# A change to a kernel

A Trainium2 kernel in Tile. Each change is traced through the code before it is run; then its result is given, and at the end why.

## The inputs

From the reference program:

~~~python
D_MODEL = 1024
BATCH = 1
SEQ = 512
DEPTH = 2
HEAD_DIM = 64
MIX_WIDTH = D_MODEL
ATT_Q_HEADS = (MIX_WIDTH // 2) // HEAD_DIM
ATT_KV_HEADS = 2
ATT_GROUP = ATT_Q_HEADS // ATT_KV_HEADS
ATT_WIDTH = ATT_Q_HEADS * HEAD_DIM
ATT_KV_WIDTH = ATT_KV_HEADS * HEAD_DIM
WINDOW = 128
BLOCK = 128
RWKV_HEADS = (MIX_WIDTH // 4) // HEAD_DIM
RWKV_WIDTH = RWKV_HEADS * HEAD_DIM
DECAY_LORA = 64
ICLR_LORA = 64
GATE_LORA = 128
RWKV_GN_EPS = 64e-5
CONV_WIDTH = MIX_WIDTH - ATT_WIDTH - RWKV_WIDTH
CONV_K = 3
ATT_PROJ_WIDTH = ATT_WIDTH + 2 * ATT_KV_WIDTH
RWKV_SIZES = (RWKV_WIDTH, RWKV_WIDTH, RWKV_WIDTH, DECAY_LORA, ICLR_LORA, GATE_LORA)
RWKV_PROJ_WIDTH = 3 * RWKV_WIDTH + DECAY_LORA + ICLR_LORA + GATE_LORA
CONV_PROJ_WIDTH = 3 * CONV_WIDTH
PROJ_WIDTH = ATT_PROJ_WIDTH + RWKV_PROJ_WIDTH + CONV_PROJ_WIDTH
D_FF = 2816
N_MOD = 9
EPS = 1e-6
kernel_name = "hymba_style_hybrid_swa_rwkv7_shortconv_macaron_adaln"
_drawn_inputs = setup_inputs
def setup_inputs(seed: int = 0) -> dict:
    key = jax.random.key(seed)
    ks = iter(jax.random.split(key, 32))
    nrm = lambda shape, s: jax.random.normal(next(ks), shape, jnp.float32) * s
    L, D = DEPTH, D_MODEL
    return {
        'x': nrm((BATCH, SEQ, D), 1.0),
        'c': nrm((BATCH, D), 1.0),
        'w_ada': nrm((L, D, N_MOD * D), 0.1 * D ** -0.5),
        'b_ada': nrm((L, N_MOD * D), 0.01),
        'g_ffn1': 1.0 + nrm((L, D), 0.05),
        'w_ffn1_in': nrm((L, D, 2 * D_FF), D ** -0.5),
        'w_ffn1_out': nrm((L, D_FF, D), D_FF ** -0.5),
        'g_mix': 1.0 + nrm((L, D), 0.05),
        'w_mix_in': nrm((L, D, PROJ_WIDTH), D ** -0.5),
        'w_mix_out': nrm((L, MIX_WIDTH, D), MIX_WIDTH ** -0.5),
        'att_q_gain': 1.0 + nrm((L, HEAD_DIM), 0.05),
        'att_k_gain': 1.0 + nrm((L, HEAD_DIM), 0.05),
        'att_sinks': nrm((L, ATT_Q_HEADS), 1.0),
        'rwkv_mu': jax.random.uniform(next(ks), (L, RWKV_PROJ_WIDTH), jnp.float32),
        'rwkv_w0': jax.random.uniform(next(ks), (L, RWKV_WIDTH), jnp.float32, -6.0, -1.0),
        'rwkv_w_w2': nrm((L, DECAY_LORA, RWKV_WIDTH), 0.1 * DECAY_LORA ** -0.5),
        'rwkv_a0': nrm((L, RWKV_WIDTH), 0.1),
        'rwkv_a_w2': nrm((L, ICLR_LORA, RWKV_WIDTH), 0.1 * ICLR_LORA ** -0.5),
        'rwkv_g_w2': nrm((L, GATE_LORA, RWKV_WIDTH), GATE_LORA ** -0.5),
        'rwkv_k_k': 1.0 + nrm((L, RWKV_WIDTH), 0.1),
        'rwkv_k_a': 1.0 + nrm((L, RWKV_WIDTH), 0.1),
        'rwkv_r_k': nrm((L, RWKV_HEADS, HEAD_DIM), 0.1),
        'rwkv_gn_w': 1.0 + nrm((L, RWKV_WIDTH), 0.05),
        'rwkv_gn_b': nrm((L, RWKV_WIDTH), 0.01),
        'conv_w': nrm((L, CONV_K, CONV_WIDTH), CONV_K ** -0.5),
        'g_ffn2': 1.0 + nrm((L, D), 0.05),
        'w_ffn2_in': nrm((L, D, 2 * D_FF), D ** -0.5),
        'w_ffn2_out': nrm((L, D_FF, D), D_FF ** -0.5),
    }
def setup_inputs(seed=0):
    import zlib
    import numpy as np
    out = dict(_drawn_inputs(seed))
    spreads = {}
    factors = {'att_q_gain': 6.777,
     'att_k_gain': 7.327,
     'att_sinks': 12.419,
     'rwkv_w_w2': 8.0,
     'rwkv_a0': 3.526,
     'rwkv_a_w2': 3.645,
     'rwkv_gn_w': 3.338,
     'rwkv_gn_b': 8.0}
    for name, (base, spread) in spreads.items():
        noise = np.random.default_rng([zlib.crc32(name.encode()), seed]).standard_normal(out[name].shape)
        drawn = base * np.exp(spread * noise) if base else spread * noise
        out[name] = __import__('jax').numpy.asarray(drawn.astype(out[name].dtype))
    for name, factor in factors.items():
        out[name] = (out[name] * factor).astype(out[name].dtype)
    return out
~~~

## The kernel

This version passes the check below. Parts that the changes do not touch are left out, as marked.

~~~python
import math
from contextlib import ExitStack, contextmanager, nullcontext
import concourse.bass as bass
import concourse.tile as tile
from concourse import mybir
from concourse._compat import with_exitstack
F32 = mybir.dt.float32
F32R = mybir.dt.float32r
I32 = mybir.dt.int32
AF = mybir.ActivationFunctionType
ALU = mybir.AluOpType
AXL = mybir.AxisListType
ORDER = mybir.DependencyInfo(mybir.DependencyClass.Sync, mybir.DependencyReason.DATA)
P = 128
D = 1024
T = 512
L = 2
KD = D // P
# ... lines 19 to 22 left out
NB = T // P
CH = 64
NC = T // CH
HB = math.exp(-0.5) / 2
BASE = 16
QE = False
TILES = ("key", "value", "q0", "q1", "q2", "q3", "lo", "k0", "r0", "v0", "c0", "u0", "o0", "k1", "r1", "v1", "gate", "c1", "u1", "o1")
STEPS = ("c0","w1","S00","x0","w1","C00","x1","c1","w1",4,"q0","q1",4,"q2","q3","D01","x2","x3","T0",4,"q4","q5","D02","x4","x5",4,"q6","q7",2,"T1",2,"u","D03","v","x6","x7","D11",2,"r","S10",1,"a0","a1","C10",1,"n0","n1","a2","l0","a3","l1","n2","n3",2,"S12","a4","l2","a5","l3",2,"C12","S13","n4","n5","a6","l4","a7","l5",2,"C13","n6","n7",1,"l6","l7",1)
PAD = 26
# ... lines 32 to 43 stand in the diff
    for name, w in spec:
        cols[name] = (n, n + w)
        n += w
    return cols, n
PAR, NPAR = _columns((
# ... lines 49 to 57 left out
def trunk_kernel(ctx, tc, ins, out, layers=L, phases=("ffn1", "mix", "ffn2")):
# ... lines 59 to 63 left out
    wp = ctx.enter_context(tc.tile_pool(name="wp", bufs=3))
# ... lines 65 to 69 left out
    dram = ctx.enter_context(tc.tile_pool(name="dram", bufs=1, space=bass.MemoryType.DRAM))
    tt, stt, ts = nc.vector.tensor_tensor, nc.vector.scalar_tensor_tensor, nc.vector.tensor_scalar
    act, mm = nc.scalar.activation, nc.tensor.matmul
    def E(name="e", dt=F32):
        return sp.tile([P, T], dt, name=name, tag="e", bufs=4)
    BANKS = ("mm", "r0", "r1", "x")
    turn = [0]
    def psum(shape, name, tag="x"):
        return ps.tile(shape, F32, name=name, tag=tag, bufs=2)
    def psmm(tags=("mm",)):
        turn[0] += 1
        return psum([P, T], "ps_mm", tags[turn[0] % len(tags)])
    def mm3(acc, w, k, x, sl, start, stop):
        wH, wL, xH, xL = w[0][:, k], w[1][:, k], x[0][:, sl], x[1][:, sl]
        mm(acc, wH, xH, start=start, stop=False)
        mm(acc, wH, xL, start=False, stop=False)
        mm(acc, wL, xH, start=False, stop=stop)
    def mm6(acc, w, k, x, start, stop):
        for n, (a, b) in enumerate(((0, 0), (0, 1), (1, 0))):
            for sl in HALVES:
                mm(acc[:, sl], w[a][:, k], x[b][:, sl], start=start and n == 0 and sl is HALVES[0], stop=stop and n == 2, skip_group_check=True)
    def split(hi, lo, src):
        nc.scalar.copy(hi, src)
        return nc.vector.tensor_sub(lo, src, hi.bitcast(F32))
# ... lines 94 to 97 left out
    HALVES = (slice(0, T // 2), slice(T // 2, T))
# ... lines 99 to 112 left out
    nc.scalar.copy(ones_r, ones_f)
    ones = ones_r.bitcast(F32)
# ... lines 115 to 137 left out
    def ada_dot(out_, w, crep):
        stt(w, w, 1.0, crep, ALU.mult, ALU.mult, accum_out=out_)
    silu_c = []
    def ada_plan(plan, bufs, crow):
# ... lines 142 to 151 left out
        def dot(p, behind=None):
            n = done[0]
            if n == len(last) or last[n][0] != p:
                return
            l, i, k = last[n][2]
            if (l, i) not in mod:
                mod[l, i] = const.tile([P, KD], F32, name=f"mod{l}_{i}")
            k0 = begun.setdefault((l, i), k)
            with tc.issue_after(behind.ins) if behind else nullcontext():
                ada_dot(mod[l, i][:, k : k + 1], rows[n], crow[0])
                if k == KD - 1 or n == len(last) - 1:
                    v = mod[l, i][:, k0 : k + 1]
                    tt(v, v, prm(l, "b_ada")[:, i * KD + k0 : i * KD + k + 1], ALU.add)
            done[0] += 1
            load(p)
        return load, dot
    def new_ss():
        return sp.tile([P, T], F32, name="ss", tag="ss")
    def add_ss(ss, i, sl=ALL):
        if ss is None:
            return
        if i == 0:
            act(ss[:, sl], h[0][:, sl], AF.Square)
        else:
            sq = square(i, sl)
            tt(ss[:, sl], ss[:, sl], sq, ALU.add)
    def square(i, sl):
        sq = E("sq")[:, sl]
        act(sq, h[i][:, sl], AF.Square)
        return sq
    def norm(l, g, ish, isc, ss, whole_=False):
        hn = [rows_of(k, ("hnH", "hnL")) for k in range(KD)]
        gm = small_.tile([P, KD], F32, name="gmod", tag="gmod")
# ... lines 185 to 194 stand in the diff
            rstd[sl.start] = r
        def spread(sl):
            r, pt = rstd[sl.start], psum([P, T // 2], "ps_rstd", "r0" if sl.start and not whole_ else "x")
            for b in range(2):
                mm(pt[:, b * P : (b + 1) * P], r[:, b : b + 1].to_broadcast([P, P]), cst("ident"), start=True, stop=True)
            rstd[sl.start] = pt
        queue = []
        def apply(sl, ks):
            for i in ks:
# ... lines 204 to 206 left out
                queue.append((i, sl, t, sh, act(a, t, AF.Identity, bias=sh)))
                if len(queue) > 1:
                    low()
        def low():
            i, sl, t, sh, a = queue.pop(0)
            return a, stt(hn[i][1][:, sl], t, sh, hn[i][0][:, sl].bitcast(F32), ALU.add, ALU.subtract)
        return hn, scale, stats, spread, apply, low
# ... lines 214 to 224 stand in the diff
    def behind_all(marks):
        with ExitStack() as stack:
            for m in marks:
                stack.enter_context(tc.issue_after(m.ins))
            yield
    def projector(srcs, hn, tags, pts=None, ahead=0, ready=None):
        ws, marks = ready or ([], ())
        def fetch(n):
            with behind_all(marks):
                ws.extend(load_w(s) for s in srcs[len(ws) : n])
        if pts is None:
            pts = [psum([P, T], "ps_mm", tag) for tag in ("mm", "mm", "r1")]
            first_, second_ = lead[0]
            lead[0] = HALVES
            for sl in (first_, second_):
                for k in range(KD):
                    for w, pt in zip(ws, pts):
                        mm3(pt[:, sl], w, k, hn[k], sl, k == 0 and sl is first_, k == KD - 1 and sl is second_)
                    yield
        else:
            ws.extend(None for _ in pts)
            fetch(len(pts) + 2)
        n0 = len(pts)
        fetch(n0 + ahead)
        yield from pts
# ... lines 250 to 256 stand in the diff
            yield pt
    def residual(pt, i, gate, ss, sl=ALL):
        done = stt(h[i][:, sl], pt, gate[:, i : i + 1], h[i][:, sl], ALU.mult, ALU.add)
        add_ss(ss, i, sl)
        return done
    def last_residual(pt, i, gate, ss, sl):
        residual(pt, i, gate, None, sl)
        return None if ss is None else square(i, sl)
    HAND = {mybir.EngineType.DVE, mybir.EngineType.Activation}
    def close(tiles, gate, ss, steps, raws):
        stats, spread, apply, low, ahead = steps
        lo_, hi_ = HALVES
        def run(pt, seq, sl, first, at=()):
            for n, (w, k, x) in enumerate(seq):
                mm3(pt, w, k, x, sl, first and n == 0, n == len(seq) - 1)
                for m, f in at:
                    if m == n:
                        f()
        def half(i, pt, sl):
            return last_residual(pt, i, gate, ss, sl)
        def into_ss(sq, sl):
            if sq is not None:
                tt(ss[:, sl], ss[:, sl], sq, ALU.add)
# ... lines 280 to 294 stand in the diff
            into_ss(sq, hi_)
            pt = bank()
# ... lines 297 to 304 stand in the diff
            ahead(3, raws[1])
            apply(hi_, range(4, KD))
            return low()
    def ffn(l, w_in, w_pair, w_s, hn, im, ss, upcoming, then, ready, first=None, late=None):
        H2 = T // 2
        NP = NF // 2
        NU = (NP + 1) // 2
        lo_, hi_ = HALVES
        with tc.tile_pool(name="act", bufs=1) as ap_:
            com = {n: tuple(ap_.tile([P, 4, H2], F32R, name=x, tag="com", bufs=8) for x in ("comH", "comL")) for n in ("P1", "P2", "T3", "T4")}
            ap_.tile([P, (512 - GAP) // 4], F32, name="gap", tag="gap")
            R = [ap_.tile([P, 2, 2, T], F32, name="raw", tag="raw", bufs=NU) for _ in range(NU)]
            spare = [R[-2][:, 0], R[-2][:, 1], R[-1][:, 0], R[-1][:, 1]]
            flat = lambda x: x.rearrange("p i t -> p (i t)")
            n_first = 4 if first else 2
            tiles = (t for t in projector([w_in[l, j, g] for j in range(2 * n_first) for g in range(2)], hn, BANKS[:3], first, 1, ready) if t is not None)
            waiting, done, after, low = [], [None], [None], [None]
            def queue_behind(*marks):
                return behind_all([m for m in marks if m])
            def hl(w):
                pair = tuple(wp.tile([P, KD, P], F32R, name=x, tag=x, bufs=4) for x in ("wH", "wL"))
                low[0] = split(*pair, w)
                return pair
            order = {}
            def raw(src, tag=None, name=None, after_=None):
                w = (ap_.tile if tag else wp.tile)([P, KD, P], F32, name=tag or "wraw", tag=tag or "wraw", bufs=1 if tag else 2)
                with queue_behind(after[0], order.get(after_)):
                    order[name] = nc.sync.dma_start(w, src)
                return w
            def corner(X):
                return tt(X[:, 0, hi_], X[:, 1, hi_], X[:, 0, hi_], ALU.subtract)
            sums = {}
            def whole(n):
                for m, k in enumerate((2 * n, 2 * n + 4)):
# ... lines 339 to 345 stand in the diff
                    x1, x2, y = spare[2 * n], spare[2 * n + 1], q[:, 2 * n : 2 * n + 2]
                    if name == "P1":
                        tt(y, x1[:, :, lo_], x1[:, :, hi_], ALU.subtract)
                    elif name == "P2":
                        stt(y, x2[:, :, hi_], -1.0, sums["P1"][:, 2 * n : 2 * n + 2], ALU.mult, ALU.subtract)
                    elif name == "T3":
                        tt(y, x2[:, :, hi_], x1[:, :, hi_], ALU.subtract)
                    else:
                        stt(y, y, -1.0, x2[:, :, lo_], ALU.mult, ALU.subtract)
                split(*com[name], q)
            P1, P2, T3, T4 = ([tuple(t[:, k] for t in com[n]) for k in range(4)] for n in ("P1", "P2", "T3", "T4"))
            B11, B21, B22 = ([tuple(t[:, sl] for t in hn[k0 + k]) for k in range(4)] for k0, sl in ((0, lo_), (4, lo_), (4, hi_)))
            def prod(pt, w, x, start, parts=(0, 1)):
                for i in parts:
                    for k in range(4):
                        wH, wL = (t[:, 4 * i + k] for t in w)
                        mm(pt[:, i], wH, x[k][0], start=start and i + k == 0, stop=False, skip_group_check=True)
                        mm(pt[:, i], wH, x[k][1], start=False, stop=False, skip_group_check=True)
                        last = mm(pt[:, i], wL, x[k][0], start=False, stop=k == 3, skip_group_check=True)
# ... lines 365 to 368 left out
            load_rows, dot_ = ada_plan(list(DOTS[l, im].items()), [flat(R[n // 2][:, n % 2]) for n in range(4, 4 + 8)], crow)
            def begin_rows():
                crow.append(ap_.tile([P, D], F32, name="crow", tag="crep", bufs=1))
                nc.sync.dma_start(crow[0], silu_c[0])
            def dots(behind, p):
                dot_(p, behind)
            def pair_in(p):
                load_rows(p)
                A = lambda g, kh: w_pair[l, p, g, kh]
                turns = ("r0", "r1") if p % 2 else ("r1", "r0")
                pD, pF, pG = (psum([P, 2, H2], n, t) for n, t in zip(("ps_d", "ps_f", "ps_g"), ("mm",) + turns))
# ... lines 380 to 382 left out
                S = raw(A(1, 0), ("sum0", "sum1")[p % 2], after_="a00")
# ... lines 384 to 386 left out
                prod(pF, S_, P1, True)
                up = half_("up")
                taken = nc.scalar.copy(up, pF)
                a00 = raw(A(0, 0), ("first", "third")[p % 2], "a00")
                prod(pD, hl(a00), B11, True)
                s1 = half_("s1") if alone else pG
                copied = nc.scalar.copy(s1, pD)
# ... lines 394 to 398 left out
                if alone:
                    a01 = raw(A(0, 1))
# ... lines 401 to 405 left out
                dots(done[0], p)
                with queue_behind(taken if alone else None):
                    second = hl(S)
                with queue_behind(front if alone else None):
                    middle = prod(pD, second, P2, False)
                s2 = half_("s2")
                order["s2"] = nc.scalar.copy(s2, pD)
# ... lines 413 to 415 left out
                else:
                    a01 = raw(A(0, 1))
# ... lines 418 to 424 left out
                dots(mark, p)
# ... lines 426 to 430 left out
                dots(mark, p)
                third = hl(a00)
                prod(pD, third, T3, False)
                mark = tt(up, pD, up, ALU.add)
                dots(mark, p)
                tt(X[:, :, hi_], up, s2, ALU.mult)
                mark = corner(X)
                dots(mark, p)
                def rest(between=None):
                    prod(pD, hl(raw(A(1, 1))), T4, False)
                    if between:
                        between()
                    return tt(X[:, :, lo_], gate, pD, ALU.mult)
                waiting.append(rest)
# ... lines 445 to 448 left out
            def sum_of(u):
                n, src = 4 * size[u], [w_s[l, 1, kh, :, tall[u]].rearrange("p k m c -> p (k m) c") for kh in range(2)]
                if u < 5:
                    S_[u] = ap_.tile([P, KD, P], F32, name="sum", tag=("sum1", "third", "crep", "first", "sum0")[u], bufs=1)
                else:
                    S_[u] = hnp.tile([P, 4, P], F32, name="rowk", tag="hn")
                queued(nc.sync, S_[u][:, :n], src[0])
                queued(nc.gpsimd, S_[u][:, :n], src[1], accum_op=ALU.add)
                ready_["S", u] = [S_[u][:, :n]]
            def out_product(rest):
# ... lines 459 to 504 left out
                            w = ap_.tile([P, KD, P], F32, name="sum", tag=("sum1", "third", "crep", "first", "sum0")[u], bufs=1)
# ... lines 506 to 517 left out
                def weights(name, u):
                    if name == "A3" and u > 1:
                        w = ap_.tile([P, 2, KD, P], F32R, name="wHL", tag="raw", bufs=NU)
                        pair = (w[:, 0], w[:, 1])
                    elif name == "A3":
                        pair = tuple(ap_.tile([P, KD, P], F32R, name=x, tag="com", bufs=8) for x in ("wH", "wL"))
                    else:
                        pair = tuple(wp.tile([P, KD, P], F32R, name=x, tag=x, bufs=4) for x in ("wH", "wL"))
                    at = 0
# ... lines 527 to 533 left out
                def parts(u):
                    return (R[u][:, : size[u], i, sl] for i in range(2) for sl in (lo_, hi_))
                def halves(name, u):
# ... lines 537 to 543 left out
                    src = {"a": a, "b": b, "c": c, "d": d}.get(name)
                    if src is None:
                        src = E("xsum").rearrange("p (i t) -> p i t", i=2)[:, : size[u]]
# ... lines 547 to 573 left out
                def run(q, us, ms):
                    pt, start = plan[q][2:4]
                    for m in ms:
                        for u in us:
                            (wH, wL), x = ready_[q, u]
                            for k in range(size[u]):
                                for n, (w, y) in enumerate(((wH, 0), (wH, 1), (wL, 0))):
                                    mm(pt[m // 2][:, m % 2], w[:, 4 * k + m], x[:, y, k], start=start and u + k + n + m % 2 == 0, stop=u == NU - 1 and n == 2, skip_group_check=True)
                def finish(q, ms):
                    pt = plan[q][2]
                    for half, sl, ends in plan[q][4]:
                        for m in ms:
                            i = 4 * half + m
                            marks[0] = stt(h[i][:, sl], pt[m // 2][:, m % 2], cg[:, i : i + 1], h[i][:, sl], ALU.mult, ALU.add)
                            if ends and ss is None:
                                queued(nc.sync, out[i, :, sl], h[i][:, sl])
                            elif ends:
                                add_ss(ss, i, sl)
# ... lines 592 to 595 left out
                rest(begin_loads)
                if ss is not None:
                    act(E("none")[:, :1], R[-1][:, 0, 0, :1], AF.Sqrt, bias=vals["eps"], scale=0.0)
                def unit(t):
                    q, u = units[t]
                    if q in (5, 6) and u >= NU - 2:
                        if u == NU - 1:
                            for g in range(2):
                                for m in (2 * g, 2 * g + 1):
                                    run(q, (NU - 2, NU - 1), (m,))
                                    if q == 6:
                                        yield m
                                if q == 5:
                                    nc.scalar.copy(pG[g], pD[g])
                    else:
                        run(q, (u,), range(4))
                        if q == 0 and u == NU - 1:
                            for g in range(2):
                                nc.scalar.copy(pG[g], pD[g])
                end = 6 * NU
                def step(t):
# ... lines 617 to 620 left out
                    if q == 4 and u:
                        a, d, b, c = parts(u - 1)
                        tt(b, a, b, ALU.subtract)
                    if q == 5 and not u:
                        a, d, b, c = parts(NU - 1)
# ... lines 626 to 630 left out
                if ss is None:
# ... lines 632 to 640 left out
                stats, spread, apply, low_, ahead = then()
                silu = im == 6
                def update(q, ms):
                    pt = plan[q][2]
                    half, sl, _ = plan[q][4][0]
                    for m in ms:
                        i = 4 * half + m
# ... lines 648 to 650 left out
                def total(sqs, sl):
                    for sq in sqs:
                        tt(ss[:, sl], ss[:, sl], sq, ALU.add)
# ... lines 654 to 656 left out
                with tc.manual_schedule(engines=HAND):
                    load("W", 1)
                    prepare(end - 2)
                    ahead(0, early[0], True)
                    prepare(end - 1)
                    ahead(1, early[1], True)
# ... lines 663 to 666 left out
                    sqs = squares(hi_, range(4))
                    total(sqs, hi_)
                    nothing(end)
                    ahead(2, early[2], True)
                    prepare(end + 1)
                    nothing(end + 1)
                    stats(hi_)
# ... lines 674 to 676 left out
                    spread(hi_)
                    prepare(end + 3)
                    nothing(end + 3)
                    nothing(end + 4)
                    apply(hi_, range(4))
                    for n, m in enumerate(unit(len(units) - 1)):
                        update(6, (m,))
# ... lines 684 to 691 stand in the diff
                    spread(lo_)
                    apply(lo_, range(KD))
                    ahead(3, early[3], True)
                    lead[0] = (hi_, lo_)
                    low_()
                    return ()
            when = dict(zip((9, 11, 12, 13, 14, 15) if first else range(6), (0, 1, "P1", "P2", "T3", "T4")))
            beside = lambda m: m in when and (combine if type(when[m]) is str else whole)(when[m])
            for p in range(NP):
                if p < n_first:
                    X = R[p // 2][:, p % 2]
                    for i in range(2):
                        j = 2 * p + i
                        pg = next(tiles)
                        beside(2 * j)
                        pu = next(tiles)
                        if j == 1 and not first:
                            load_rows(1)
# ... lines 710 to 715 stand in the diff
                            up = E("up")
                            tt(s, pg, rstd, ALU.mult)
                            act(s, s, AF.Silu, bias=bias[:, 2 * j : 2 * j + 1])
                            stt(up, pu, -1.0, rstd, ALU.mult, ALU.mult)
                            mark = stt(X[:, i], up, bias[:, 2 * j + 1 : 2 * j + 2], s, ALU.subtract, ALU.mult)
# ... lines 721 to 726 left out
                        if first:
                            for _ in range(5 - i if p == 1 else 3):
                                dots(mark, p)
# ... lines 730 to 736 left out
    def mix(l, hn, ss, mp, then, ready):
# ... lines 738 to 740 left out
        def pair(name):
# ... lines 742 to 752 left out
        def headsum(src, name, tag="x"):
            pt = psum([P, T], name, tag)
            mm(pt, cst("bones"), src, start=True, stop=True)
            return pt
        def behind(m, other):
            if other is not None:
                tc.add_manual_dep(m.ins, other.ins.name, ORDER, reason="neighbours on the array run together")
        chunks = lambda t: t.rearrange("p (c t) -> p c t", t=CH)
# ... lines 761 to 768 left out
        got = {}
        def shifted(pt, j, z):
            act(z, pt, AF.Copy, scale=got["om"][:, j : j + 1])
            got["moved"] = stt(z[:, 1:], pt[:, : T - 1], mu[:, j : j + 1], z[:, 1:], ALU.mult, ALU.add)
            return z
        def products():
            tiles = projector([wi[l, n] for n in range(20)], hn, ("mm",), ready=ready)
            later = []
            def tile_():
                pt = None
                while pt is None:
                    pt = next(tiles)
                    if pt is None:
# ... lines 782 to 792 left out
            got.update(om=om, w0h=w0h, a0h=a0h)
            qr = mp.tile([P, 4, T], F32, name="qr", tag="qr")
            rq = small("rq", NB * 8)
            got.update(qr=qr, rq=rq)
            sqs, yc, conv, seen = [], [], {}, set()
            into = {"r": r_, "k": k_, "v": v_}
            own = [U(1, n, [P, D]) for n in ("crow", "wada", "wada", "wada")]
# ... lines 800 to 805 stand in the diff
                kind, q = name[0], int(name[1]) if name[1:].isdigit() else None
                if name == "key":
                    sq = EA("ksq")
                    act(sq, pt, AF.Square)
                    kt = A("kt")
                    nc.scalar.copy(kt, pt)
                    got["kt"] = kt
                    def scale_key(sq, kt):
                        pk = headsum(sq, "ps_ks")
                        rk = EA("rk")
                        act(rk, pk, AF.Sqrt, bias=vals["eps"], scale=1.0 / CH)
                        nc.vector.reciprocal(rk, rk)
                        stt(kt, kt, gqk, rk, ALU.mult, ALU.mult)
                    later.append([2, lambda sq=sq, kt=kt: scale_key(sq, kt)])
                elif name == "value":
                    vr = EA("vr")
                    nc.scalar.copy(vr, pt)
                    yield
                    pv = psum([P, NB, P], "ps_vt")
                    for b in range(NB):
                        nc.tensor.transpose(pv[:, b], vr[:, b * P : (b + 1) * P], cst("ident"))
                    got["V"] = blocks(A("V"))
                    nc.scalar.copy(got["V"], pv)
                elif kind == "q":
                    nc.scalar.copy(qr[:, q], pt)
                    got["moved"] = lows[0]
# ... lines 832 to 837 stand in the diff
                            for i in range(4):
# ... lines 839 to 850 stand in the diff
                elif kind in into:
                    into[kind][q] = shifted(pt, {"r": 0, "k": 2, "v": 4}[kind] + q, S(q, kind))
                elif name == "gate":
                    gd = shifted(pt, 7, mp.tile([P, T], F32, name="gd", tag="gd"))
                    act(gd, gd, AF.Tanh, scale=0.5)
                    ts(gd, gd, 0.5, 0.5, ALU.mult, ALU.add)
                    got["gd"] = gd
                elif kind == "c":
                    cc = EA("conv_c")
                    nc.scalar.copy(cc, pt)
# ... lines 861 to 865 left out
                    ts(cv, u, cwp[:, 4 + q : 5 + q], None, ALU.mult)
                    stt(cv[:, 1:], u[:, : T - 1], cwp[:, 2 + q : 3 + q], cv[:, 1:], ALU.mult, ALU.add)
                    stt(cv[:, 2:], u[:, : T - 2], cwp[:, q : q + 1], cv[:, 2:], ALU.mult, ALU.add)
                    conv[q] = cv
                else:
# ... lines 871 to 878 stand in the diff
                    if seen >= {"lo", f"k{q}", f"r{q}", f"v{q}"}:
                        done.add(f"rwkv{q}")
            xs = [pair(f"y{k}") for k in range(6)]
            for k in (4, 5):
                split(*xs[k], yc[k - 4])
# ... lines 884 to 888 left out
            got["xs"] = xs
            for i in range(KD - 2):
                w = load_w(wo1[l, i, :, :6], 6)
                pt = psmm()
# ... lines 893 to 897 left out
            for i in (6, 7):
                hl = tuple(mp.tile([P, KD, P], F32R, name=x, tag="u0", bufs=4) for x in ("wH", "wL"))
                last.append((i, load_w(wo1[l, i], KD, None, hl), psmm()))
            got["last"] = last
            for i, w, pt in last:
                for n, k in enumerate((4, 0, 1, 2, 3, 5)):
# ... lines 904 to 906 left out
        def rwkv(q):
            R = f"r{q}"
            c1 = slice(q, q + 1)
            cw = slice(q * P, (q + 1) * P)
            lo = got["lo"]
            pw, pa = (psum([P, T], n, R) for n in ("ps_w", "ps_a"))
            with tc.manual_schedule(engines={mybir.EngineType.PE}):
                for sl in HALVES:
                    for pt, r in ((pw, rows[0]), (pa, rows[1])):
                        mm(pt[:, sl], lw[r, cw], lo[r, sl], start=True, stop=True, skip_group_check=True)
            yield 1.7
            kp = prm(l, "kk")[:, c1]
            sq = EQ(q, "kksq")
            act(sq, k_[q], AF.Square, scale=kp)
            d0 = EQ(q, "decay")
            act(d0, pw, AF.Tanh, bias=got["w0h"][:, c1], scale=0.5)
            act(d0, d0, AF.Exp, bias=vals["nhb"], scale=-HB)
            a_ = S(q, "a")
            act(a_, pa, AF.Tanh, bias=got["a0h"][:, c1], scale=0.5)
            pk = headsum(sq, "ps_kk", R)
# ... lines 927 to 938 left out
            nc.vector.reciprocal(iP, Pt)
            nc.vector.reciprocal(rn, rn)
# ... lines 941 to 951 left out
            tt(AR[:, 0, :, 1:], chunks(Pt)[:, :, : CH - 1], chunks(kk)[:, :, 1:], ALU.mult)
            nc.vector.tensor_copy(AR[:, 0, :, 0], chunks(kk)[:, :, 0])
# ... lines 954 to 956 left out
            tt(AR[:, 1], chunks(r_[q]), chunks(Pt), ALU.mult)
# ... lines 958 to 960 left out
            def pairs(src, name, other):
                M = U(q, name, [P, 2, NB, 2, CH])
                pts = [psum([P, NB, 2, CH], "ps_c", R) for _ in range(2)]
                with tc.manual_schedule(engines={mybir.EngineType.PE}):
                    for b in range(NB):
                        for e in range(2):
                            for c in range(2):
                                n = 2 * b + c
                                m = mm(pts[e][rows[c], b], src[rows[e], n * CH : (n + 1) * CH], AR[rows[e], :, n], start=True, stop=True)
# ... lines 970 to 983 left out
            for c in range(2):
                for m in range(NM):
                    n = (c * NM + m) * 2 * NB
                    p0 = c * CH + m * BASE
                    src = dl[p0 : p0 + BASE, :, m * BASE : (m + 1) * BASE]
                    nc.sync.dma_start(G[n : n + 2 * NB], src.rearrange("r n t -> n r t"))
# ... lines 990 to 1003 left out
            def tmajor(src, name):
                pt = psum([P, NB, P], name, R)
                for b in range(NB):
                    nc.tensor.transpose(pt[:, b], src[:, b * P : (b + 1) * P], cst("ident"))
                return pt
            def tcopy(src, name):
                t = blocks(S(q, name))
                nc.scalar.copy(t, tmajor(src, "ps_" + name))
                return t
            def alphas():
                pt = tmajor(AR[:, 0].rearrange("p c t -> p (c t)"), "ps_ta")
                for e in range(2):
                    nc.scalar.copy(AX[:, e, :, 0], pt[:, :, rows[e]])
# ... lines 1017 to 1024 left out
            px = psum([P, 2, NB, CH], "ps_xv", R)
# ... lines 1026 to 1029 left out
            nc.scalar.copy(AX[:, :, :, 1], px)
# ... lines 1031 to 1044 left out
            def each(name, lhs, rhs):
                pt = psum([P, 2, NB, CH], name, R)
# ... lines 1047 to 1063 left out
            for e in range(2):
                pt = psum([P, NB, P], "ps_w2", R)
# ... lines 1066 to 1070 left out
            GT = chunks(S(q, "GT"))
            N = chunks(S(q, "N"))
            pgs = [psum([P, 2, NB, CH], "ps_gn", R) for _ in range(2)]
# ... lines 1074 to 1083 left out
            for c, pg in enumerate(pgs):
# ... lines 1085 to 1091 left out
            pos = [psum([P, 2, NB, CH], "ps_o", R) for _ in range(2)]
            with tc.manual_schedule(engines={mybir.EngineType.PE}):
                for b in range(NB):
                    for c, e in ce:
                        m = mm(pos[c][rows[e], 0, b], Wn[rows[c], e, b, :CH], B_[rows[c], e, b, 1], start=True, stop=True)
                        behind(m, other)
                    for c, e in ce:
                        mm(pos[c][rows[e], 1, b], Wn[rows[c], e, b, CH:], B_[rows[c], e, b, 1], start=True, stop=False)
# ... lines 1100 to 1107 stand in the diff
                for e in range(2):
                    mm(pt[rows[e]], GT[rows[e], c], St[rows[e], c], start=True, stop=True)
                stt(St[:, c + 1], pt, pc[:, c : c + 1], N[:, c], ALU.mult, ALU.add)
                yield 0.6
            pt = psum([P, NC, CH], "ps_ys", R)
# ... lines 1113 to 1115 left out
            tt(chunks(y)[:, 1:], chunks(y)[:, 1:], pt[:, 1:], ALU.add)
            yield 1.2
            sq = EQ(q, "gnsq")
            act(sq, y, AF.Square)
            pv = headsum(sq, "ps_v", R)
            rs = EQ(q, "gnrs")
            act(rs, pv, AF.Sqrt, bias=vals["gneps"], scale=1.0 / CH)
            nc.vector.reciprocal(rs, rs)
# ... lines 1124 to 1126 left out
            if q == 0:
                got["gw"] = mp.tile([P, 2 * P], F32, name="gw", tag="lw")
                nc.sync.dma_start(got["gw"], ins["gw2"][l])
            while "gd" not in got:
                yield 0.0
            pg = psum([P, T], "ps_g", R)
            mm(pg, got["gw"][:, cw], got["gd"], start=True, stop=True)
# ... lines 1134 to 1136 left out
        def attention():
            kt, V, qr, rq = got["kt"], got["V"], got["qr"], got["rq"]
            snk = prm(l, "sinks").rearrange("p (i g) -> p g i", g=2)
            def scores(b):
# ... lines 1141 to 1145 left out
                for i0 in (0, 2):
                    pts = [psum([P, 2, 2, P], "ps_sc") for _ in range(2)]
                    with tc.manual_schedule(engines={mybir.EngineType.PE}):
                        for i in range(2):
                            for g, pt in enumerate(pts):
# ... lines 1151 to 1155 left out
                    for Sc, pt in zip(both, pts):
                        if b:
                            nc.scalar.copy(Sc[:, i0 : i0 + 2], pt[:, :, 0])
                        free[0] = nc.vector.copy_predicated(Sc[:, i0 : i0 + 2], rep("mq", 2).bitcast(I32), pt[:, :, 1])
                    yield 1.0
                for g, Sc in enumerate(both):
                    softmax(b, g, Sc)
                return both
            def softmax(b, g, Sc):
                rqb = rq.rearrange("p (b i g) -> p b g i", i=4, g=2)[:, b, g]
# ... lines 1166 to 1177 left out
                nc.vector.reciprocal(den, den)
                tt(Sc, Sc, den.unsqueeze(2).to_broadcast([P, 4, P]), ALU.mult)
            made, free = [None], [None]
            def turned(b, Sc):
                pt = psum([P, 4, P], "ps_pt")
# ... lines 1183 to 1185 left out
                for name, src in (("mc", b), ("mp", b - 1))[: 1 + (b > 0)]:
                    t = E("p" + name)
                    made[0] = tt(t.rearrange("p (i q) -> p i q", q=P), pt, rep(name, 4), ALU.mult)
                    both.append((t, src))
                return both
            for b in range(NB):
                qs = slice(b * P, (b + 1) * P)
                pm = []
                for Sc in (yield from scores(b)):
                    pm.append(turned(b, Sc))
                    yield 0.4
                po = psum([P, 4, P], "ps_av")
                for n in range(len(pm[0])):
                    for g in range(2):
                        t, src = pm[g][n]
                        m = mm(po[rows[g]].rearrange("p i q -> p (i q)"), V[:, src, rows[g]], t, start=n == 0, stop=n == len(pm[0]) - 1)
                        behind(m, made[0])
                free[0] = nc.scalar.copy(qr[:, :, qs], po)
# ... lines 1204 to 1209 left out
        def product_step():
# ... lines 1211 to 1213 left out
            if step is None:
# ... lines 1215 to 1239 left out
        steps = then()
        raws = mp.tile([P, 2, KD, P], F32, name="wraw", tag="qr")
# ... lines 1242 to 1251 left out
        seq = lambda w, ks: [(w, k, xs[k]) for k in ks]
        return close([(i, pt, seq(w, (6, 7)), seq(w, (4, 0, 1, 2, 3, 5, 6, 7))) for i, w, pt in got["last"]], cm, ss, steps, (None, None))
    what = {"ffn1": ("g1", 0), "mix": ("gm", 3), "ffn2": ("g2", 6)}
    seq = [(l, p) for l in range(layers) for p in phases]
# ... lines 1256 to 1264 left out
    def begin(pool):
# ... lines 1266 to 1268 left out
        col = {n: pool.tile([P, KD], F32, name=n, tag=n) for n in ("sum", "gb", "gm0", "sh0")}
        w4, wH, wL = (pool.tile([P, 4, KD, P], dt, name=n, tag=n) for n, dt in (("w4", F32), ("w4H", F32R), ("w4L", F32R)))
        src = ins["w1i"][0, :2].rearrange("j g p k c -> p (j g) k c")
# ... lines 1272 to 1292 left out
        def dots(i, m):
            for n in range(2):
                ada_dot(col["sum"][:, 2 * m + n : 2 * m + n + 1], wa[i, m][:, n], crep)
            made(i, m, col["sum"][:, 2 * m : 2 * m + 2])
# ... lines 1297 to 1308 left out
        def normed(what_, k):
            c = slice(k, k + 1)
            if what_ == "a":
                hn.append(rows_of(k, ("hnH", "hnL")))
# ... lines 1313 to 1319 left out
        pw = psum([P, T], "ps_warm", "r1")
# ... lines 1321 to 1325 left out
        crep = pool.tile([P, D], F32, name="crep", tag="crep")
        def c_row(hf):
            pt = psum([P, 4, P], "ps_crep")
            for k in range(4):
                mm(pt[:, k], cT[:, 4 * hf + k : 4 * hf + k + 1].to_broadcast([P, P]), cst("ident"), start=True, stop=True)
            act(crep[:, hf * 512 : hf * 512 + 512], pt.rearrange("p k n -> p (k n)"), AF.Silu)
        silu_c.append(dram.tile([P, D], F32, name="silu_c", tag="silu_c", bufs=1))
# ... lines 1333 to 1341 left out
        with tc.manual_schedule(engines=HAND | {mybir.EngineType.PE}):
            pss = psum([P, T], "ps_ss")
            sqs = {}
            def square_(k):
                sqs[k] = E("sq")
                act(sqs[k], h[k], AF.Square)
            def total(m):
                for c in range(4):
                    mm(pss[32 * c : 32 * c + 32], ones[:, :32], sqs[4 * m + c], start=m == 0, stop=m == 1, skip_group_check=True)
            def turned():
                x, pt = E("sst"), psum([P, NB], "ps_sst")
                nc.scalar.copy(x, pss)
# ... lines 1354 to 1357 left out
            pts = [psum([P, T], "ps_mm", tag) for tag in ("mm", "mm", "r1", "r0")]
            def spread():
                pt = psum([P, T], "ps_rstd", "r0")
                for b in range(NB):
                    mm(pt[:, b * P : (b + 1) * P], r[:, b : b + 1].to_broadcast([P, P]), cst("ident"), start=True, stop=True)
                nc.scalar.copy(rstd, pt)
            rstd = new_ss()
            groups = [(n, k) for m in range(4) for k in (2 * m, 2 * m + 1) for n in range(4)]
            def product():
                n, k = groups.pop(0)
                mm6(pts[n], (wH[:, n], wL[:, n]), k, xs[k], k == 0, k == KD - 1)
            for step in STEPS:
                if type(step) is int:
# ... lines 1371 to 1380 left out
                elif step[0] == "T":
                    total(int(step[1]))
                elif step == "u":
                    turned()
                elif step == "r":
                    spread()
                elif step[0] in "anl":
                    normed(step[0], int(step[1]))
                elif step == "v":
                    nc.vector.reciprocal(r, r)
                else:
                    {"S": sums, "C": columns, "D": dots}[step[0]](int(step[1]), int(step[2]))
        nc.sync.dma_start(silu_c[0], crep)
        pt = psum([P, T], "ps_brow")
# ... lines 1395 to 1400 left out
        nc.scalar.copy(brow, pt)
        pt = psum([P, 4], "ps_bias")
# ... lines 1403 to 1407 left out
    with tc.tile_pool(name="first", bufs=1) as fp:
        hn, first, late = begin(fp)
    ready = None
    for n, (l, p) in enumerate(seq):
        im = what[p][1]
        nss = new_ss() if n + 1 < len(seq) else None
        nxt, ws = [], []
        def then():
            if nss is None:
                return [lambda *_: None] * 5
            nhn, scale, *steps = normed(n + 1, nss)
# ... lines 1419 to 1425 stand in the diff
        else:
            w = "w1" if p == "ffn1" else "w2"
            marks = ffn(l, ins[w + "i"], ins[w + "p"], ins[w + "s"], hn, im, nss, first_weights(n + 1) if nss else (), then, ready, first, late if first else None)
        first = None
        hn, ready = (nxt[0], (ws, marks)) if nxt else (None, None)
def lay_out(i):
# ... lines 1432 to 1441 left out
    a["crep"] = c(np.broadcast_to(i["c"].reshape(1, D), (P, D)))
# ... lines 1443 to 1451 left out
    cols_ = {"key": np.r_[512:640], "value": np.r_[640:768], "lo": rw(6), "gate": rw(7)}
# ... lines 1453 to 1486 left out
def kernel(**inputs):
# ... lines 1488 to 1492 left out
    ins = {k[3:]: nc.dram_tensor(k, v.shape, mybir.dt.from_np(v.dtype), kind="ExternalInput").ap() for k, v in arrays.items()}
# ... lines 1494 to 1498 left out
~~~

## The check

Each version is built for the chip and then run in the instruction-level simulator with its race detector on. The run must end, and the outputs must be finite and agree with the reference within bounds. A version can fail by a data race, a semaphore race, a deadlock, NaN or inf, wrong values, a read of memory that it has not written, or a refusal by the build. The simulator fills memory that was never written with NaN and refuses most reads of bytes that still belong to an earlier tile. Tile gives a tile its slot at its first write; tiles of one tag take their slots in the order in which the code first writes them, while other ready work may be reordered; a deadlock over slots is found when the kernel is built. The race detector takes semaphore waits and drains, with what follows from them, as order. Queue order serves between TensorE's matmuls and transposes, except in the row-tile case below; on another engine it does not order a compute instruction's write after an earlier compute instruction's read, whatever the distance. It also counts as data races, when nothing orders them, two engines on one PSUM bank and 32-partition quadrant, reads included; two matmuls from different row tiles of one tiling mode into one bank and quadrant; and two Pool instructions in which different Q7 cores both read or both write the same 16 partitions, the cores being counted from each operand's start partition. A wait on an engine's compute instruction covers its earlier compute instructions. Most reads of SBUF or PSUM bytes last written under another tensor's name are refused, padding included.

## Change 1, to the kernel above

~~~diff
--- before.py
+++ after.py
@@ -32,12 +32,12 @@
 GAP = 448
 GROUPS = ((0, 12), (12, 22))
 DOTS = {
-    (0, 0): {1: (0, 1, 2, 3, 4, 5, 6, 7), 2: (0, 1, 2, 3, 0), 3: (1, 2, 3), 4: (0, 1, 2, 3, 1), 5: (4, 5, 6, 7), 6: (4, 5, 6, 7), 7: (4, 5, 6, 7), 8: (5, 6, 7, 5), 9: (6, 7, 6), 10: (7, 7)},
-    (0, 6): {2: (0, 1, 2, 3), 3: (4, 5, 6, 7), 4: (2, 3, 4, 5), 5: (6, 7, 2, 3), 6: (5, 6, 7, 4), 7: (5, 6, 7, 4), 8: (5, 6, 7, 5), 9: (6, 7, 6), 10: (7, 7)},
-    (1, 6): {2: (0, 1), 3: (4, 5), 4: (2, 3), 5: (6, 7)},
+    (0, 0): {1: (0, 1, 2, 3, 4, 5, 6, 7), 2: (0, 1, 2, 3, 0), 4: (0, 1, 2, 3), 5: (4, 5, 6, 7), 6: (4, 5, 6, 7), 7: (4, 5, 6, 7), 8: (5, 6, 7), 9: (6, 7), 10: (7,)},
+    (0, 6): {2: (0, 1, 2, 3), 3: (4, 5, 6, 7), 4: (2, 3, 4, 5), 5: (6, 7, 2, 3), 6: (5, 6, 7, 4), 7: (5, 6, 7, 4), 8: (5, 6, 7), 9: (6, 7), 10: (7,)},
+    (1, 6): {2: (0, 1), 3: (4, 5), 4: (2, 3)},
 }
 DOTS[1, 0] = DOTS[0, 6]
-MIX_DOTS = ("q1", "q2", "q3", "lo", "k0", "r0")
+MIX_DOTS = ("q1", "q2", "q3", "q3", "q3", "sum", "sum", "root", "root", "lo", "lo", "k0", "r0")
 RWKV_WORK, ATT_WORK, FILL_WORK = 29.8, 15.2, 129.6
 def _columns(spec):
     cols, n = {}, 0
@@ -185,10 +185,12 @@
         rstd = {}
         def scale(ks=slice(0, KD)):
             stt(gm[:, ks], mod[l, isc][:, ks], 1.0, prm(l, g)[:, ks], ALU.add, ALU.mult)
-        def stats(sl):
+        def stats(sl, sq=None):
             pt = psum([P, 2], "ps_ss")
+            parts = [x for x in (ss[:, sl], sq) if x is not None]
             for b in range(2):
-                mm(pt[:, b : b + 1], ss[:, sl][:, b * P : (b + 1) * P], ones[:, :1], start=True, stop=True)
+                for x in parts:
+                    mm(pt[:, b : b + 1], x[:, b * P : (b + 1) * P], ones[:, :1], start=x is parts[0], stop=x is parts[-1])
             r = E("rstd")[:, :2]
             act(r, pt, AF.Sqrt, bias=vals["eps"], scale=1.0 / D)
             nc.vector.reciprocal(r, r)
@@ -214,11 +216,14 @@
     loads = []
     lows = [None]
     lead = [HALVES]
-    def load_w(src, n=KD, raw=None, pair=None, here=False):
+    def load_w(src, n=KD, raw=None, pair=None, here=False, parts=False):
         w = raw or wp.tile([P, KD, P], F32, name="wraw", tag="wraw", bufs=2)
         wH, wL = pair or (wp.tile([P, KD, P], F32R, name=x, tag=x, bufs=4) for x in ("wH", "wL"))
         if not here:
             loads.append(nc.sync.dma_start(w[:, :n], src))
+        if parts:
+            nc.scalar.copy(wH, w)
+            return wH, wL, lambda: nc.vector.tensor_sub(wL, w, wH.bitcast(F32))
         lows[0] = split(wH[:, :n], wL[:, :n], w[:, :n])
         return wH, wL
     @contextmanager
@@ -250,7 +255,7 @@
         for n in range(n0, len(srcs)):
             fetch(n + 1 + ahead)
             w = ws[n]
-            pt = psmm(tags)
+            pt = psum([P, T], "ps_mm", "r0") if n == n0 == 3 else psmm(tags)
             for k in range(KD):
                 mm6(pt, w, k, hn[k], k == 0, k == KD - 1)
                 yield
@@ -280,15 +285,18 @@
         def bank():
             return psmm(BANKS[1:3])[:, : T // 2]
         with tc.manual_schedule(engines=HAND):
-            for i, pt, rest, seq in tiles:
+            for n, (i, pt, rest, seq) in enumerate(tiles):
                 first = pt is None
                 pt = bank() if first else pt[:, : T // 2]
                 run(pt, rest, lo_, first)
-                into_ss(half(i, pt, lo_), lo_)
+                sq = half(i, pt, lo_)
+                if not n:
+                    into_ss(sq, lo_)
+                    low_part = ahead(2, raws[0], parts=True)
+            low_part()
             (i, _, _, seq), (i2, _, _, seq2) = tiles
             pt = bank()
-            run(pt, seq, hi_, True, ((4, lambda: stats(lo_)), (7, lambda: spread(lo_))))
-            ahead(2, raws[0])
+            run(pt, seq, hi_, True, ((4, lambda: stats(lo_, sq)), (7, lambda: spread(lo_))))
             apply(lo_, range(2))
             sq = half(i, pt, hi_)
             apply(lo_, range(2, 4))
@@ -297,8 +305,7 @@
             run(pt, seq2, hi_, True)
             sq = half(i2, pt, hi_)
             apply(lo_, range(4, 6))
-            into_ss(sq, hi_)
-            stats(hi_)
+            stats(hi_, sq)
             apply(lo_, range(6, KD))
             spread(hi_)
             apply(hi_, range(4))
@@ -339,7 +346,7 @@
                     for i in range(2):
                         tt(spare[2 * n + m][:, i], *(t.bitcast(F32) for t in hn[k + i]), ALU.add)
             def combine(name):
-                tags = {"P1": "first", "P2": "sum1", "T3": "first"} if first else {"P1": "crep", "P2": "sum1", "T3": "crep"}
+                tags = {"P1": "third", "P2": "sum1", "T3": "third"} if first else {"P1": "crep", "P2": "sum1", "T3": "crep"}
                 q = sums["P2"] if name == "T4" else ap_.tile([P, 4, H2], F32, name="q", tag=tags[name], bufs=1)
                 sums[name] = q
                 for n in range(2):
@@ -684,8 +691,8 @@
                         sqs = squares(lo_, (m,))
                         if n < 3:
                             apply(hi_, range(4 + n, 5 + n))
-                        total(sqs, lo_)
-                    stats(lo_)
+                            total(sqs, lo_)
+                    stats(lo_, sqs[0])
                     if silu:
                         act(E("none")[:, :1], vals["eps"], AF.Silu)
                     apply(hi_, range(7, KD))
@@ -710,6 +717,8 @@
                         if first and not crow:
                             begin_rows()
                             load_rows(0)
+                        if first and j == 6:
+                            load_rows(3)
                         s = E("silu")
                         if first and j < 2:
                             rstd, bias = late
@@ -800,6 +809,10 @@
             load_rows, dot = ada_plan([(n, (n % 3,)) for n in range(len(MIX_DOTS))], own[1:], own)
             nc.gpsimd.dma_start(own[0], silu_c[0])
             load_rows(1)
+            def dots(name):
+                for n, at in enumerate(MIX_DOTS):
+                    if at == name:
+                        dot(n, got["moved"])
             for name in TILES:
                 pt = yield from tile_()
                 seen.add(name)
@@ -832,6 +845,7 @@
                     sqs.append(E("qsq") if QE else S(q % 2, "qsq"))
                     act(sqs[-1], pt, AF.Square)
                     if len(sqs) == 4:
+                        dots("q3")
                         yield
                         pq = psum([P, T], "ps_q")
                         with tc.manual_schedule(engines={mybir.EngineType.PE}):
@@ -839,12 +853,15 @@
                                 mm(pq[32 * i : 32 * i + 32], cst("bones")[:, CH - 16 : CH + 16], sqs[i], start=True, stop=True)
                         qs = EA("qsum")
                         nc.scalar.copy(qs, pq)
+                        got["moved"] = lows[0]
+                        dots("sum")
                         yield
                         pq = psum([P, NB, P], "ps_qt")
                         for b in range(NB):
                             nc.tensor.transpose(pq[:, b], qs[:, b * P : (b + 1) * P], cst("ident"))
                         act(rq.rearrange("p (b i g) -> p b i g", i=4, g=2), pq.rearrange("p b (i g r) -> p b i g r", i=4, g=2)[:, :, :, :, 0], AF.Sqrt, bias=vals["eps64"])
-                        nc.vector.reciprocal(rq, rq)
+                        got["moved"] = nc.vector.reciprocal(rq, rq)
+                        dots("root")
                 elif name == "lo":
                     got["lo"] = shifted(pt, 6, S(1, "lo"))
                     act(got["lo"][:64], got["lo"][:64], AF.Tanh)
@@ -871,8 +888,8 @@
                     cv = conv[q]
                     tt(cv, pt, cv, ALU.mult)
                     yc.append(cv)
-                if name in MIX_DOTS:
-                    dot(MIX_DOTS.index(name), got["moved"])
+                if name != "q3":
+                    dots(name)
                 if seen >= {"key", "value", "q0", "q1", "q2", "q3"}:
                     done.add("att")
                 for q in range(2):
@@ -1100,8 +1117,8 @@
                     for c, e in ce:
                         mm(pos[c][rows[e], 1, b], vN[rows[c], b, rows[e]], K_[rows[c], e, b, 1], start=False, stop=True)
             for c, po in enumerate(pos):
+                nc.scalar.copy(chunks(y)[:, c::2], po[:, 1])
                 tt(chunks(RT)[:, c::2], po[:, 0], AR[:, 1, c::2], ALU.add)
-                nc.scalar.copy(chunks(y)[:, c::2], po[:, 1])
             yield 2.2
             for c in range(1, NC - 1):
                 pt = psum([P, CH], "ps_s", R)
@@ -1419,7 +1436,11 @@
             nxt.append(nhn)
             scale()
             srcs = first_weights(n + 1)
-            return steps + [lambda k, raw, here=False: ws.append(load_w(srcs[k], KD, raw, None, here))]
+            def ahead(k, raw, here=False, parts=False):
+                wH, wL, *low = load_w(srcs[k], KD, raw, None, here, parts)
+                ws.append((wH, wL))
+                return low[0] if low else None
+            return steps + [ahead]
         if p == "mix":
             with tc.tile_pool(name="mix", bufs=1) as mp:
                 marks = mix(l, hn, nss, mp, then, ready)
~~~

### Trace

1. The hunks, in the diff's order.
 - `DOTS` and `MIX_DOTS`: how many modulation rows each phase handles, and in which row buffer.
 - `stats`: an optional second operand, summed in the `[P, 2]` PSUM tile.
 - `load_w(parts=)`: only the high copy is issued, and the low subtraction is returned as a function.
 - `projector`: the tile with n == n0 == 3 takes tag `r0`.
 - `close`: new order of squares, `stats` and `ahead(2)`.
 - `combine`: tag `third` in place of `first` in the first ffn.
 - End of `ffn`: the last square goes to `stats`, not `total`.
 - `load_rows(3)` at j == 6 in the first ffn.
 - `mix`: a `dots(name)` helper, with new points `sum` and `root`.
 - `rwkv`: the order of two reads of `po` is swapped.
 - `then`: `ahead` becomes a function that returns the low step.

2. `DOTS`: how many rows are needed? `ada_dot(mod[l, i][:, k : k + 1], ...)` fills one column of a `[P, KD]` tile. Two layers, `N_MOD` = 9 and KD = 8 give 144 columns. `begin` makes columns 2m and 2m+1 for i in {0, 1} and m in 0..3; `STEPS` names S00, D01, D02, D03, D11, S10, S12 and S13. That is 16 columns of layer 0, so 128 remain for the plans.

3. The old counts by phase. (0, 0): 8+5+3+5+4+4+4+4+3+2 = 42. Mix: 6, sum 48. (0, 6): 24+4+3+2 = 33, sum 81. (1, 0): 33, sum 114. Mix: 6, sum 120. (1, 6): 8, sum 128. The constants of the passing code match the need exactly. The sum of 48 is also exactly layer 0, i = 2..7, which the next norm wants at the end of the first mix.

4. The new counts. (0, 0): 8+5+4+4+4+4+3+2+1 = 35. `MIX_DOTS` has 13 names, sum 48, which again meets i = 6 and 7 in time. (0, 6): 24+3+2+1 = 30, sum 78. (1, 0), the same dictionary: 30, sum 108, where 104 are needed by the second mix. Mix: 13, sum 121, where 120 are needed. (1, 6) has pairs 2, 3 and 4 with two rows each: 6, sum 127.

5. Is the one missing row made anywhere else? After the second mix, 121 rows are done, of which the last is (1, 8, 0). Seven columns remain and the plan of (1, 6) holds six, reaching k = 6. `if n == len(last) or last[n][0] != p: return` makes further `dots` calls do nothing. The bias branch `n == len(last) - 1` adds to `k0 : k + 1`, which ends at column 6. The `begin` steps did not change, and `range(len(MIX_DOTS))` gives exactly 13. The inside of `ada_plan` is partly left out; the printed `rows[n]` and `last[n][2]` show one column per plan row.

6. Who reads column 7? In the last ffn2, `finish` computes `stt(h[i][:, sl], pt[...], cg[:, i : i + 1], ...)` with i = 4*half + m, up to 7. The line defining `cg` is left out, but the gate of ffn2 is i = 8 by the `what` table (im = 6, then shift, scale, gate). `mod1_8` is a fresh tile of the `const` pool, and no printed line fills its column 7. The gate for output block 7 therefore comes from memory nobody wrote.

7. Row points in `mix`. Are the 13 dots taken in order? `dots("q1")` takes n = 0, `q2` takes 1, `q3` takes 2..4 before its yield, `sum` 5..6, `root` 7..8, then `lo`, `k0` and `r0`. `TILES` keeps that order, and `if name != "q3"` stops a repeat. All 13 are reached, so the shortage is not larger.

8. `stats` with two parts: for each b, the first matmul has start and the second stop. The start for b = 1 clears the bank's bits after column 0 has finished, and the Trainium skill's PSUM page says that this clears bits, not data. Sound.

9. `close`: in the loop n = 0 adds its square into `ss`, while the square of n = 1 stays in `sq`. The lambda with `sq` runs inside `run`, before `sq = half(i, pt, hi_)` rebinds it. For the hi half, the earlier square's addition is in left-out lines; the printed removal sends only the last `sq` to `stats(hi_, sq)`. `ahead(..., parts=True)` would fail on the lambda for a missing `nss`, but `mix` is never the last phase.

10. `load_w(parts)`: `nc.scalar.copy(wH, w)` comes first, and `low_part()` reads wH and w later, with nothing rewriting either in the printed lines. `ws` gets the pair, and its low half is written before `close` ends.

11. End of `ffn`: for n = 3, `total` is skipped and `sqs[0]` holds that one square, so each square counts once.

12. Tag `third` with one buffer: P1 is read by `combine("P2")` before T3 is first written under that tag. The raw load `third` serves odd pairs from p = 5, after T3's split. The `r0` tile in `projector` has two slots, and earlier tenants of that tag have readers that are already issued.

13. The `po` swap: both engines read the same bank, and Tile serialises two engines on a bank within a tensor. `chunks(y)` and `chunks(RT)` are different destinations.

14. Weighing: the ordering changes close, and the riskiest of them is `sq` in `stats`, closed by the lambda's early call. The row count does not close: 127 of 128 columns are made, on every schedule, and `mod1_8` column 7 is read as a gate. The forecast is a read of memory that was never written, which the simulator's fill would show as NaN in output block 7. The left-out part of `ada_plan` is the remaining doubt.

Verdict before the run: it reads memory that it has not written, or goes out of bounds (chance of passing: 13 in 100).

### Result

The version read memory that it had not written, or went out of bounds.

~~~text
RuntimeError: Attempt to read data for sbuf tensor mod1_8_16978 (id: 1858) accessed memory that's partially uninitialized
~~~

## Trying a fix

Steps 4 to 6 found it: `mod1_8` in the message is layer 1, i = 8, and the plan `(1, 6)`, cut to six rows, stops at column 6, at 127 of 128. One more row is needed; pair 5 held two before, and every other phase meets its need.

~~~diff
--- before.py
+++ after.py
@@ -35,5 +35,5 @@
     (0, 0): {1: (0, 1, 2, 3, 4, 5, 6, 7), 2: (0, 1, 2, 3, 0), 4: (0, 1, 2, 3), 5: (4, 5, 6, 7), 6: (4, 5, 6, 7), 7: (4, 5, 6, 7), 8: (5, 6, 7), 9: (6, 7), 10: (7,)},
     (0, 6): {2: (0, 1, 2, 3), 3: (4, 5, 6, 7), 4: (2, 3, 4, 5), 5: (6, 7, 2, 3), 6: (5, 6, 7, 4), 7: (5, 6, 7, 4), 8: (5, 6, 7), 9: (6, 7), 10: (7,)},
-    (1, 6): {2: (0, 1), 3: (4, 5), 4: (2, 3)},
+    (1, 6): {2: (0, 1), 3: (4, 5), 4: (2, 3), 5: (6,)},
 }
 DOTS[1, 0] = DOTS[0, 6]
~~~

The plan `(1, 6)` now has seven rows, so 121 + 7 = 128, and column 7 of `mod1_8` gets both its dot and its bias through `k == KD - 1`. Buffer 6 at pair 5 stood in the passing kernel, and pair 5 made two dots there, so no new tile or space arises. The remaining risk is a race or value fault in the reordered `close` or `stats` that the early stop hid. Chance of passing: 87 in 100.

The patched version passed the check.

The passing run bears out the row count: with `5: (6,)` the unwritten read of `mod1_8` is gone, and no second fault showed. The patched version was not run on a chip. The patch cures the fault by making the missing column. It gives up one of the two row removals at pair 5 and keeps the rest. The hunks for `close`, `stats` and `po` passed only together. No second place needs mending.

## Why change 1 failed

Every plan row fills one column through `mod[l, i][:, k : k + 1]`, so the rows over all phases have to cover the columns that are read and that `begin` does not make. Before the change the tables met that total exactly, with no row to spare. On a chip (not run), nothing printed would fill the column either, so output block 7 would be gated by leftover SBUF bytes.

The trace in hindsight. The forecast was right. Steps 4 and 5 decided it, and the patched version, with one row more, passed.

Step 9 is false in "the earlier square's addition is in left-out lines". The kernel prints `into_ss(sq, hi_)` directly before the second `pt = bank()`, so the first hi square is added there, and only the second goes to `stats`.

Step 14 is false in "would show as NaN in output block 7": the run was refused at the read of `mod1_8`.

Step 6 rested on the unprinted line defining `cg`, and step 5 partly on the unprinted part of `ada_plan`. The message settles that the tile is `mod1_8` and that part of it is unwritten; it does not print the column or the reading instruction.

To carry over. When a change redistributes hand-listed work that fills a tile column by column, total the entries up to each read and over every phase, reused entries counted each time, and compare with the columns that are read by then.
